# A change to a kernel

A Trainium2 kernel in Tile. Each change is traced through the code before it is run; then its result is given, and at the end why.

## The inputs

From the reference program:

~~~python
D_MODEL = 2048
BATCH = 1
SEQ = 512
DEPTH = 2
CHUNK = 64
Q_BLOCK = 128
N_A = DEPTH // 2
N_B = DEPTH - N_A
RWKV_HEAD = 64
RWKV_HEADS = D_MODEL // RWKV_HEAD
DECAY_LORA = max(32, int(round(1.8 * D_MODEL ** 0.5 / 32)) * 32)
AAA_LORA = max(32, int(round(1.8 * D_MODEL ** 0.5 / 32)) * 32)
GN_EPS = 64e-5
DIFF_HEADS = D_MODEL // 256
DIFF_HEAD_DIM = D_MODEL // DIFF_HEADS // 2
SUBLN_EPS = 1e-5
DEEPNORM_ALPHA = (2.0 * DEPTH) ** 0.25
DEEPNORM_BETA = (8.0 * DEPTH) ** -0.25
LN_EPS = 1e-5
kernel_name = "yoco_rwkv7_diffattn_deepnorm"
_drawn_inputs = setup_inputs
def setup_inputs(seed: int = 0) -> dict:
    key = jax.random.key(seed)
    ks = jax.random.split(key, 32)
    C, H, N, dh = D_MODEL, RWKV_HEADS, RWKV_HEAD, DIFF_HEAD_DIM
    f32 = jnp.float32
    nrm = lambda k, shape, s: jax.random.normal(k, shape, f32) * s
    return {
        "x": jax.random.normal(ks[0], (BATCH, SEQ, C), f32),
        "a_mu_proj": jax.random.uniform(ks[1], (N_A, 4, C), f32),
        "a_mu_lora": jax.random.uniform(ks[2], (N_A, 2, C), f32),
        "a_w_in": nrm(ks[3], (N_A, 4, C, C), C ** -0.5),
        "a_w0": jax.random.uniform(ks[4], (N_A, C), f32, -6.0, 0.0),
        "a_w1": nrm(ks[5], (N_A, C, DECAY_LORA), C ** -0.5),
        "a_w2": nrm(ks[6], (N_A, DECAY_LORA, C), 0.1 * DECAY_LORA ** -0.5),
        "a_a0": nrm(ks[7], (N_A, C), 0.5),
        "a_a1": nrm(ks[8], (N_A, C, AAA_LORA), C ** -0.5),
        "a_a2": nrm(ks[9], (N_A, AAA_LORA, C), 0.3 * AAA_LORA ** -0.5),
        "a_k_k": 0.85 + nrm(ks[10], (N_A, C), 0.05),
        "a_k_a": 1.0 + nrm(ks[11], (N_A, C), 0.05),
        "a_r_k": -0.04 + nrm(ks[12], (N_A, H, N), 0.1),
        "a_gn_g": 1.0 + nrm(ks[13], (N_A, C), 0.05),
        "a_gn_b": nrm(ks[14], (N_A, C), 0.01),
        "a_w_out": nrm(ks[15], (N_A, C, C), C ** -0.5 * DEEPNORM_BETA),
        "w_k_shared": nrm(ks[16], (C, C), C ** -0.5),
        "w_v_shared": nrm(ks[17], (C, C), C ** -0.5),
        "b_w_qg": nrm(ks[18], (N_B, C, 2 * C), C ** -0.5),
        "b_lambda": nrm(ks[19], (N_B, 4, dh), 0.1),
        "b_subln_g": 1.0 + nrm(ks[20], (N_B, 2 * dh), 0.05),
        "b_w_out": nrm(ks[21], (N_B, C, C), C ** -0.5 * DEEPNORM_BETA),
        "ln_g": 1.0 + nrm(ks[22], (DEPTH, C), 0.05),
        "ln_b": nrm(ks[23], (DEPTH, C), 0.01),
    }
def setup_inputs(seed=0):
    import zlib
    import numpy as np
    out = dict(_drawn_inputs(seed))
    spreads = {}
    factors = {'a_mu_lora': 5.817,
     'a_w1': 8.0,
     'a_w2': 8.0,
     'a_a1': 2.852,
     'a_a2': 2.835,
     'a_k_k': 7.453,
     'a_k_a': 6.206,
     'a_gn_g': 6.546,
     'a_gn_b': 25.435,
     'b_lambda': 8.0,
     'b_subln_g': 8.0,
     'ln_b': 3.693}
    for name, (base, spread) in spreads.items():
        noise = np.random.default_rng([zlib.crc32(name.encode()), seed]).standard_normal(out[name].shape)
        drawn = base * np.exp(spread * noise) if base else spread * noise
        out[name] = __import__('jax').numpy.asarray(drawn.astype(out[name].dtype))
    for name, factor in factors.items():
        out[name] = (out[name] * factor).astype(out[name].dtype)
    return out
~~~

## The kernel

This version passes the check below. Parts that the changes do not touch are left out, as marked.

~~~python
import math
from contextlib import ExitStack
import numpy as np
import concourse.bass as bass
import concourse.tile as tile
from concourse import mybir
from concourse._compat import with_exitstack
F32 = mybir.dt.float32
F32R = mybir.dt.float32r
I32 = mybir.dt.int32
AF = mybir.ActivationFunctionType
ALU = mybir.AluOpType
AX = mybir.AxisListType
PSUM = bass.MemoryType.PSUM
DRAM = bass.MemoryType.DRAM
P = 128
C = 2048
T = 512
NT = C // P
HALF = 8
L = 64
NCH = T // L
NPAIR = NT
GRP = 4
LORA = 96
K0 = math.exp(-0.5)
ALPHA = (2.0 * 2) ** 0.25
LN_EPS = 1e-5
GN_EPS = 64e-5
SUBLN_EPS = 1e-5
NH = 8
WL = 3
DH = 128
SCALE = DH ** -0.5
LAM_INIT = 0.8 - 0.6 * math.exp(-0.3 * 1)
RSQRT_SEED = float(0x5F1FFFF9)
RS_C = -0.703952253 * 0.375
C_ID, C_ONE, C_OB, C_CEN, C_LE, C_LT, C_HS, C_Q, C_SC, C_DIST = 0, 128, 256, 384, 512, 576, 640, 642, 646, 1158
N_DIST = 128 + 256 + 384 + 512
N_CONST = C_DIST + N_DIST
VECS = ["mu0", "mu1", "mu2", "mu3", "ml0", "ml1", "w0", "a0", "kk", "ka", "rk", "gg", "gb", "lg0", "lg1", "lb0", "lb1"]
def const_table():
    t = np.zeros((P, N_CONST), np.float32)
    i = np.arange(P)
    same = (i[:, None] // L == i[None, :] // L).astype(np.float32)
    t[:, C_ID:C_ID + P] = np.eye(P)
    t[:, C_ONE:C_ONE + P] = 1.0
    t[:, C_OB:C_OB + P] = same
    t[:, C_CEN:C_CEN + P] = np.eye(P) - same / L
    j = (i % L)[:, None]
    s = np.arange(L)[None, :]
    t[:, C_LE:C_LE + L] = j <= s
    t[:, C_LT:C_LT + L] = j < s
    t[:, C_HS] = i < L
    t[:, C_HS + 1] = i >= L
    t[:, C_Q:C_Q + 4] = i[:, None] // (L // 2) == np.arange(4)[None, :]
    t[:, C_SC:C_SC + T] = (np.arange(T) % L != 0)[None, :]
    o = C_DIST
    for b in range(4):
        n = (b + 1) * P
        tq = b * P + i[:, None]
        tk = np.arange(n)[None, :]
        d = np.abs(tq - tk).astype(np.float32)
        d[(tk // L) > (tq // L)] = 1e30
        t[:, o:o + n] = d
        o += n
    return t
class Fill:
    def __init__(self):
        self.t, self.jobs = 0, []
    def add(self, job, delay=0):
        self.jobs.append([self.t + delay, job])
    def tick(self):
        self.t += 1
        for j in list(self.jobs):
            if j[0] <= self.t:
                try:
                    j[0] = self.t + next(j[1])
                except StopIteration:
                    self.jobs.remove(j)
    def drain(self):
        while self.jobs:
            self.tick()
@with_exitstack
def trunk(ctx, tc, xT, wts, vecs, wa1, wa2, lamb, subg, consts, outT):
    nc = tc.nc
    V, S, G = nc.vector, nc.scalar, nc.gpsimd
    fill = Fill()
    def mm(*args, **kw):
        tc.keep_in_program_order(nc.tensor.matmul(*args, **kw))
    def transpose(*args):
        tc.keep_in_program_order(nc.tensor.transpose(*args))
    def dma(dst, src):
        tc.keep_in_program_order(nc.sync.dma_start(dst, src))
    def dma_x(dst, src):
        tc.keep_in_program_order(G.dma_start(dst, src))
    const = ctx.enter_context(tc.tile_pool(name="const", bufs=1))
    dram = ctx.enter_context(tc.tile_pool(name="dram", bufs=1, space=DRAM))
    wp = ctx.enter_context(tc.tile_pool(name="wp", bufs=2))
    xa = ctx.enter_context(tc.tile_pool(name="xa", bufs=NT))
    ps_mm = ctx.enter_context(tc.tile_pool(name="ps_mm", bufs=2, space=PSUM))
    cst = const.tile([P, C_SC], F32, name="cst")
    ident = cst[:, C_ID:C_ID + P]
    ones = cst[:, C_ONE:C_ONE + P]
    onesb = cst[:, C_OB:C_OB + P]
    cen = cst[:, C_CEN:C_CEN + P]
    m_le = cst[:, C_LE:C_LE + L]
    m_lt = cst[:, C_LT:C_LT + L]
    hsel = cst[:, C_HS:C_HS + 2]
    quad = cst[:, C_Q:C_Q + 4]
    vec = const.tile([P, len(VECS), NT], F32, name="vec")
    def vcol(name, m):
        k = VECS.index(name)
        return vec[:, k, m:m + 1]
    blocks = [(wts[f"in{i}"], m) for i in range(4) for m in range(NT)] + [(wts["oa"], m) for m in range(NT)]
    order = []
    for h in range(NH):
        order += [(h, kind, e) for kind in ("kvqg" if h < NH - 2 else "kvq") for e in range(2)]
    order += [(h, "g", e) for h in (NH - 2, NH - 1) for e in range(2)]
    blocks += [(wts[kind], 2 * h + e) for h, kind, e in order]
    blocks += [(wts["ob"], m) for m in range(NT)]
    paired = [i * NT for i in range(4)] + [5 * NT]
    QT = 4
    quarters = []
    for b in range(len(blocks)):
        if b in paired:
            quarters += [(b + e, q) for q in range(4) for e in range(2)]
        elif b - 1 not in paired:
            quarters += [(b, q) for q in range(4)]
    halves = [(b, q // 2) for b, q in quarters if q % 2 == 0]
    raws, wparts, place = {}, {}, {bq: i for i, bq in enumerate(quarters)}
    loaded, pieces = [0], []
    def w_load(first=False):
        if loaded[0] < len(halves):
            b, hf = halves[loaded[0]]
            loaded[0] += 1
            w, m = blocks[b]
            raws[b, hf] = wp.tile([P, HALF, P], F32, tag="wraw", name="wraw", bufs=WL)
            if first:
                pieces.extend((raws[b, hf][:, k:k + QT], w[m, :, hf * HALF + k:hf * HALF + k + QT, :])
                              for k in range(0, HALF, QT))
            else:
                S.dma_start(raws[b, hf], w[m, :, hf * HALF:(hf + 1) * HALF, :])
    def w_split(i):
        if i < len(quarters):
            b, q = quarters[i]
            k = q % 2 * QT
            raw = raws[b, q // 2][:, k:k + QT]
            hi = wp.tile([P, QT, P], F32R, tag="whi", name="whi", bufs=3)
            lo = wp.tile([P, QT, P], F32R, tag="wlo", name="wlo", bufs=3)
            S.copy(hi, raw)
            V.tensor_sub(lo, raw, hi.bitcast(F32))
            wparts[b, q] = (hi, lo)
            if q % 2:
                w_load()
    at = [0]
    def step(ps, b, kt, xparts):
        k = kt % QT
        if k == 0:
            w_split(place[b, kt // QT] + 2)
        hi, lo = wparts[b, kt // QT]
        xh, xl = xparts[kt]
        mm(ps, lhsT=hi[:, k, :], rhs=xh, start=(kt == 0), stop=False)
        mm(ps, lhsT=hi[:, k, :], rhs=xl, start=False, stop=False)
        mm(ps, lhsT=lo[:, k, :], rhs=xh, start=False, stop=(kt == NT - 1))
    def product(xparts, after=None):
        ps = ps_mm.tile([P, T], F32, tag="mm", name="mm")
        for kt in range(NT):
            step(ps, at[0], kt, xparts)
            if after is not None:
                after(kt)
            fill.tick()
        at[0] += 1
        return ps
    def products(xparts, n, begin, end, make=None, after=None):
        first = 0
        if at[0] in paired:
            pss = [ps_mm.tile([P, T], F32, tag="mm", name="mm") for _ in range(2)]
            for e in range(2):
                begin(e)
            for kt in range(NT + 1):
                if make is not None:
                    make()
                if kt < NT:
                    step(pss[0], at[0], kt, xparts)
                    fill.tick()
                if kt == NT - 1:
                    end(0, pss[0])
                if kt:
                    step(pss[1], at[0] + 1, kt - 1, xparts)
                    fill.tick()
            end(1, pss[1])
            at[0] += 2
            first = 2
        for p in range(first, n):
            begin(p)
            end(p, product(xparts, after if p == n - 1 else None))
    def split(src, pool):
        hi = pool.tile([P, T], F32R, tag="xh", name="xh")
        lo = pool.tile([P, T], F32R, tag="xl", name="xl")
        S.copy(hi, src)
        V.tensor_sub(lo, src, hi.bitcast(F32))
        return hi, lo
    def rsqrt(src, pool, shape, tag, bufs=2, act=False):
        def t(n):
            return pool.tile(shape, F32, tag=tag + n, name="nr" + n, bufs=bufs)
        def square(dst, y, scale):
            if act:
                S.activation(dst, y, AF.Square, scale=scale)
            else:
                V.scalar_tensor_tensor(dst, y, scale * scale, y, ALU.mult, ALU.mult)
        y, u = t("y"), t("u")
        V.tensor_scalar(y.bitcast(I32), src.bitcast(I32), -0.5, RSQRT_SEED, ALU.mult, ALU.add)
        square(u, y, 1.0)
        V.tensor_mul(u, u, src)
        V.scalar_tensor_tensor(y, u, -2.38924456, y, ALU.add, ALU.mult)
        square(u, y, 0.703952253)
        V.tensor_mul(u, u, src)
        V.scalar_tensor_tensor(u, u, -10.0 / 3.0, u, ALU.add, ALU.mult)
        V.scalar_tensor_tensor(y, u, 5.0, y, ALU.add, ALU.mult)
        return y
    def x_tile(m, first=False):
        xt = (p0 if first else pm).tile([P, T + 1], F32, tag="xin", name="xin", bufs=4 if first else 3)
        (dma if first else dma_x)(xt, xT[m])
        return xt
    def mix(xt, i, m, on_pool):
        sc, mu = omu[:, i, m:m + 1], vec[:, i, m:m + 1]
        xp = xt[:, 0:T]
        t = pm.tile([P, T], F32, tag="xm", name="xm", bufs=3)
        S.mul(t, xt[:, 1:T + 1], sc)
        if on_pool:
            G.tensor_scalar(xp, xp, mu, 0.0, ALU.mult, ALU.add)
            G.tensor_add(t, t, xp)
        else:
            V.scalar_tensor_tensor(t, xp, mu, t, ALU.mult, ALU.add)
        return t
    class Mixed:
        def __init__(self, i, every=2):
            self.i, self.every, self.parts, self.x = i, every, [], []
        def make(self):
            m = len(self.parts)
            while len(self.x) < min(m + 4, NT):
                self.x.append(x_tile(len(self.x), self.i == 0))
            lo = xa.tile([P, T], F32R, tag="xl", name="xl")
            hi = xa.tile([P, T], F32R, tag="xh", name="xh")
            raw = mix(self.x[m], self.i, m, m > 1 and m % 2 == 1 if self.i == 0 else m % 3 == 2)
            S.copy(hi, raw)
            V.tensor_sub(lo, raw, hi.bitcast(F32))
            self.parts.append((hi, lo))
        def early(self, kt):
            if kt % self.every == 0:
                self.make()
        def late(self):
            if len(self.parts) < NT:
                self.make()
    def dtile(name, shape):
        return dram.tile(shape, F32, name=name)
    def dtiles(name, shape):
        return [dtile(f"{name}{p}", shape) for p in range(NPAIR)]
    d_r, d_y = (dtiles(n, [P, T]) for n in ("d_r", "d_y"))
    d_ar = dtiles("d_ar", [P, 2, T])
# ... lines 262 to 264 left out
    NSYS = GRP * 2 * NCH
# ... lines 266 to 272 left out
    HEADS = ((0, lo_), (1, hi_))
    done = set()
    def until(*keys):
        while not all(k in done for k in keys):
            yield 1
    def ch(t):
        return t.rearrange("p (c t) -> p c t", t=L)
    def over(m, shape):
        return m.rearrange("p (o t) -> p o t", o=1).broadcast_to(shape)
    ctxM = ExitStack()
    pm = ctxM.enter_context(tc.tile_pool(name="pm", bufs=1))
    ctx1 = ExitStack()
    pl1 = ctx1.enter_context(tc.tile_pool(name="pl1", bufs=1))
    ps_b = [ctx1.enter_context(tc.tile_pool(name="ps_k", bufs=6, space=PSUM))]
    def big():
        return ps_b[0].tile([P, T], F32, tag="big", name="big")
    h_w, h_a = [], []
    warm = pl1.tile([P, 1], F32, name="warm")
    G.memset(warm, 0.0)
    S.activation(warm, warm, AF.Tanh)
    scm = pl1.tile([P, T], F32, name="scm")
    ctx0 = ExitStack()
    p0 = ctx0.enter_context(tc.tile_pool(name="p0", bufs=1))
    w2t = {}
    def load_w2(p):
        w2s = pl1.tile([LORA, 2, P], F32, tag="w2s", name="w2s", bufs=2)
        dma(w2s, wa2[:, :, p * P:(p + 1) * P])
        w2t[p] = w2s
    def parts(src, pool, shape, tag, bufs):
        hi = pool.tile(shape, F32R, tag=tag + "h", name="hi", bufs=bufs)
        lo = pool.tile(shape, F32R, tag=tag + "l", name="lo", bufs=bufs)
        S.copy(hi, src)
        V.tensor_sub(lo, src, hi.bitcast(F32))
        return hi, lo
    def mm3(ps, a, b, start=True, stop=True):
        mm(ps, lhsT=a[0], rhs=b[0], start=start, stop=False)
        mm(ps, lhsT=a[0], rhs=b[1], start=False, stop=False)
        mm(ps, lhsT=a[1], rhs=b[0], start=False, stop=stop)
    def low_rank():
        def load(m):
            raw = p0.tile([P, 2, 2, LORA], F32, tag="w1", name="w1r", bufs=1)
            dma(raw, wa1[:, m:m + 2])
            return raw
        dma(scm, consts[:, C_SC:C_SC + T])
        ahead = load(0)
        yield 4
        ps_w = big()
        ps_a = big()
        xt = x_tile(0, True)
        yield 3
        last = None
        for m in range(NT + 1):
            if m < NT:
                if m % 2 == 0:
                    raw, ahead = ahead, load(m + 2) if m + 2 < NT else None
                    wh, wl = parts(raw, p0, [P, 2, 2, LORA], "w1", 2)
                w = [(wh[:, m % 2, i], wl[:, m % 2, i]) for i in range(2)]
                tw = parts(mix(xt, 4, m, False), p0, [P, T], "xl", 4)
                ta = parts(mix(xt, 5, m, True), p0, [P, T], "xl", 4)
                if m + 1 < NT:
                    xt = x_tile(m + 1, True)
                last, now = (m, w, tw, ta), last
                yield 4
            else:
                now = last
            if now is not None:
                m_, w, tw, ta = now
                mm3(ps_w[:LORA], w[0], tw, m_ == 0, m_ == NT - 1)
                yield 1
                mm3(ps_a[:LORA], w[1], ta, m_ == 0, m_ == NT - 1)
            yield 4
        t = pm.tile([P, T], F32, tag="xm", name="xm", bufs=3)
        S.activation(t[:LORA], ps_w[:LORA], AF.Tanh)
        h_w.extend(parts(t[:LORA], pl1, [LORA, T], "hw", 1))
        h_a.extend(parts(ps_a[:LORA], pl1, [LORA, T], "ha", 1))
        done.add("lora")
    def store_r(p, rs):
        yield 3
        dma(d_r[p], rs)
        done.add(("r", p))
    xr = Mixed(0)
    for j in range(WL):
        w_load(True)
    for j in (0, 2, 1, 3):
        xr.x.append(x_tile(len(xr.x), True))
        dma(*pieces[j])
        if j == 0:
# ... lines 360 to 362 left out
    omu = const.tile([P, 6, NT], F32, name="omu")
    V.tensor_scalar(omu, vec[:, 0:6], -1.0, 1.0, ALU.mult, ALU.add)
    der = const.tile([P, 4, NT], F32, name="der")
# ... lines 366 to 369 left out
    xr.make()
    w_split(0)
    w_split(1)
    xr.make()
    xr.make()
    xk = Mixed(1)
    dma(cst, consts[:, :C_SC])
    fill.add(low_rank(), 34)
    def begin_r(p):
        if p == NPAIR - 2:
            load_w2(0)
    def end_r(p, ps):
        rs = p0.tile([P, T], F32, tag="rs", name="rs", bufs=2)
        S.copy(rs, ps)
        fill.add(store_r(p, rs))
    products(xr.parts, NPAIR, begin_r, end_r, xr.late, xk.early)
    while "lora" not in done or ("r", NPAIR - 1) not in done:
        fill.tick()
    ctx0.close()
    p1 = ctx1.enter_context(tc.tile_pool(name="p1", bufs=1))
    ctxI = ExitStack()
    inv = ctxI.enter_context(tc.tile_pool(name="inv", bufs=1, side="right"))
    bda = inv.tile([P, 4, P], F32, name="bda")
    bdx2 = inv.tile([P, 4, P], F32, name="bdx2")
    bd1 = [p1.tile([P, NCH, P], F32, name=f"bd1{i}") for i in range(2)]
    for t_ in bd1:
        G.memset(t_, 0.0)
    def t1(name, bufs=1):
        return p1.tile([P, T], F32, tag=name, name=name, bufs=bufs)
    pre = {}
    def decay(p):
        rt = t1("rt", 2)
        dma(rt, d_r[p])
        w2h, w2l = parts(w2t.pop(p), pl1, [LORA, 2, P], "w2", 1)
        yield 2
        if p + 1 < NPAIR:
            load_w2(p + 1)
        pw = big()
        mm3(pw, (w2h[:, 0], w2l[:, 0]), h_w)
        sg = t1("sg")
        S.activation(sg, pw, AF.Tanh, scale=0.5, bias=der[:, 0, p:p + 1])
        V.tensor_scalar(sg, sg, 0.5, 0.5, ALU.mult, ALU.add)
        cs = t1("cs")
        V.tensor_tensor_scan(cs, scm, sg, 0.0, ALU.mult, ALU.add)
        gx = p1.tile([P, NCH, L + 1], F32, tag="gx", name="gx", bufs=2)
        G.memset(gx[:, :, 0:1], 1.0)
        S.activation(gx[:, :, 1:L + 1], ch(cs), AF.Exp, scale=-K0)
        gi = t1("gi", 2)
        S.activation(gi, cs, AF.Exp, scale=K0)
        yield 3
        pa = big()
        mm3(pa, (w2h[:, 1], w2l[:, 1]), h_a)
        ta = t1("ta", 2)
        S.activation(ta, pa, AF.Tanh, scale=0.5, bias=der[:, 1, p:p + 1])
        kp = t1("kp", 2)
        S.activation(kp, ta, AF.Identity, scale=der[:, 2, p:p + 1], bias=der[:, 3, p:p + 1])
        AR = p1.tile([P, 2, T], F32, tag="AR1", name="AR1", bufs=2)
        V.tensor_mul(ch(AR[:, 1]), ch(rt), gx[:, :, 1:L + 1])
        kz = p1.tile([P, 2 * T + NCH], F32, tag="kz", name="kz", bufs=2)
        V.tensor_copy(kz[:, 2 * T:], gx[:, :, L:L + 1].rearrange("p c o -> p (c o)"))
        pre[p] = (rt, gx, gi, ta, kp, AR, kz)
    def phase1(p, ks):
        rt, gx, gi, ta, kp, AR, kz = pre.pop(p)
        sq = t1("sq")
        S.activation(sq, ks, AF.Square, scale=vcol("kk", p))
        V.tensor_mul(kp, ks, kp)
        yield 2
        pn = big()
        for b in range(4):
            mm(pn[:, 2 * b:2 * b + 2], lhsT=sq[:, b * P:(b + 1) * P], rhs=hsel, start=True, stop=True)
        nv = p1.tile([P, 8], F32, tag="nv", name="nv", bufs=2)
        rb = p1.tile([P, 8, L], F32, tag="rb", name="rb")
        with tc.high_priority():
            V.tensor_scalar_max(nv, pn[:, 0:8], 1e-24)
            rn = rsqrt(nv, p1, [P, 8], "n8")
            S.mul(rb, rn.rearrange("p (b o) -> p b o", o=1).broadcast_to([P, 8, L]), RS_C)
        V.scalar_tensor_tensor(kz[:, T:2 * T], rt, vcol("rk", p), kp, ALU.mult, ALU.mult)
        yield 7 if p < NPAIR - 2 else 10
        bd = bd1[p % 2]
        pi = big()
        for b in range(4):
            transpose(pi[:, b * P:(b + 1) * P], rb[:, 2 * b:2 * b + 2, :].rearrange("p a b -> p (a b)"), ident)
        kk = t1("kkn")
        V.scalar_tensor_tensor(kk, ks, vcol("kk", p), pi, ALU.mult, ALU.mult)
        V.tensor_mul(ch(AR[:, 0]), ch(kk), gx[:, :, 0:L])
        V.scalar_tensor_tensor(kk, ta, 1.0, kk, ALU.add, ALU.mult)
        for h, r in HEADS:
            V.scalar_tensor_tensor(bd[r, :, h * L:(h + 1) * L], ch(kk[r]), 0.5, ch(gi[r]), ALU.mult, ALU.mult)
        yield 7 if p < NPAIR - 2 else 10
        V.tensor_mul(kz[:, 0:T], kp, gi)
        dma(d_ar[p], AR)
        yield 1
        ab = p1.tile([P, 2, NCH, L], F32, tag="ab", name="ab", bufs=2)
        for q in range(2):
            cq = slice(q * 4, q * 4 + 4)
            pab = big()
            for i in range(4):
                c = q * 4 + i
                mm(pab[:, i * P:(i + 1) * P], lhsT=bd[:, c, :], rhs=AR[:, :, c * L:(c + 1) * L], start=True, stop=True)
            pv = pab.rearrange("p (c two t) -> p c two t", two=2, t=L)
            S.copy(ab[:, 0, cq], pv[:, :, 0])
            V.tensor_tensor(ab[:, 1, cq], pv[:, :, 1], over(m_le, [P, 4, L]), ALU.mult)
            yield 2
        dma(d_kz[p], kz)
        dma(d_be[p], bd)
        yield 3
        dma(d_rb[p], ab[:, 1])
        g, pl = p // GRP, p % GRP
        for h, r in HEADS:
            s0 = (pl * 2 + h) * NCH
            dma(d_au[g][s0:s0 + NCH].rearrange("c j t -> j c t"), ab[h * L:h * L + H2, 0])
            dma(d_ad[g][s0:s0 + NCH].rearrange("c j t -> j c t"), ab[h * L + H2:(h + 1) * L, 0, :, H2:L])
        done.add(("p1", p))
    NS = 4
    def solve(g):
        yield from until(("p1", g * GRP + GRP - 1))
        yield 6
        z = inv.tile([P, H2, H2], F32, tag="z", name="z")
        at_ = inv.tile([P, H2, H2], F32, tag="at", name="at")
# ... lines 489 to 493 left out
        for j in range(H2 - 1):
            n = j + 1
            ni = H2 - 1 - j
            tm = inv.tile([P, 256], F32, tag="tm", name="tm")
# ... lines 498 to 502 left out
        zt = inv.tile([P, H2, H2], F32, tag="at", name="zt")
# ... lines 504 to 509 left out
    def join(g):
        yield from until(("inv", g))
        yield 6
        def sets(ap):
            return ap.rearrange("(e s) j t -> (s j) e t", s=4)
        def diagonal(dst, src):
            G.tensor_tensor(dst.rearrange("p e (s t) -> p e s t", t=H2),
                            src.rearrange("p e (o t) -> p e o t", o=1).broadcast_to([P, NS, 4, H2]),
                            quad.rearrange("p (a s b) -> p a s b", a=1, b=1).broadcast_to([P, NS, 4, H2]), ALU.mult)
        def small(name):
            return inv.tile([P, NS, H2], F32, tag=name, name=name)
# ... lines 521 to 545 left out
    def each_group(f):
        for g in range(NPAIR // GRP):
            yield from f(g)
# ... lines 549 to 551 left out
    def begin_k(p):
        fill.add(decay(p), (8, 16, 9)[p] if p < 3 else 0)
    def end_k(p, ps):
        ks = t1("ks", 2)
        S.copy(ks, ps)
        fill.add(phase1(p, ks))
    products(xk.parts, NPAIR, begin_k, end_k, xk.late, xv_.early)
    ctx2 = ExitStack()
    p2 = None
    fixed, vts, lds, sts = {}, {}, {}, {}
    def open_p2():
        nonlocal p2, ps_u, ps_y
        ctx1.close()
        p2 = ctx2.enter_context(tc.tile_pool(name="p2", bufs=2, reuse_waits="tile"))
        ps_b[0] = ctx2.enter_context(tc.tile_pool(name="ps_b", bufs=3, space=PSUM))
        ps_u = ctx2.enter_context(tc.tile_pool(name="ps_u", bufs=2, space=PSUM))
        ps_y = ctx2.enter_context(tc.tile_pool(name="ps_y", bufs=1, space=PSUM))
        for nm in ("K", "X"):
            fixed[nm] = p2.tile([P, NCH, P], F32, name=f"bd{nm}", bufs=1)
            G.memset(fixed[nm], 0.0)
        for i in range(2):
            fixed[i] = p2.tile([P, 2, NCH, P], F32, name=f"qs{i}", bufs=1)
            G.memset(fixed[i], 0.0)
    ps_u = ps_y = None
    def load_b(p):
        yield from until(("p1", p))
        B = p2.tile([P, NCH, P], F32, tag="B", name="B", bufs=1)
        dma(B, d_be[p])
        lds[p] = [B]
    def load_k(p):
        for h, r in HEADS:
            dma(fixed["K"][r, :, (1 - h) * L:(2 - h) * L], ch(d_kz[p][r, 0:T]))
        yield 0
    def load_ar(p):
        AR = p2.tile([P, 2, T], F32, tag="AR", name="AR", bufs=1)
        dma(AR, d_ar[p])
        lds[p].append(AR)
        done.add(("ar", p))
        yield 0
    def load_x(p):
        yield from until(("x", p))
        X = fixed["X"]
        g, pl = p // GRP, p % GRP
        R = sts[p]["R"]
        bz = p2.tile([P, T], F32, tag="bz", name="bz", bufs=1)
        gls = p2.tile([P, NCH], F32, tag="gls", name="gls", bufs=3)
# ... lines 598 to 607 left out
    def start_loads(p, delay=0):
        for f in (load_b, load_ar, load_k):
            fill.add(f(p), delay)
    def phase2(p):
# ... lines 612 to 614 left out
        (B, AR), vt = lds.pop(p), vts.pop(p)
        R = p2.tile([P, NCH, 2, L], F32, tag="R", name="R", bufs=1)
        st = sts[p] = dict(R=R)
        fill.add(load_x(p), 2)
        K, X, Q = fixed["K"], fixed["X"], fixed[p % 2]
        LAR = p2.tile([P, 2, 2, NCH, L], F32, tag="LAR", name="LAR")
        W = p2.tile([P, 2, NCH, 2, L], F32, tag="W", name="W")
# ... lines 622 to 650 left out
        if more:
            fill.add(load_ar(p + 1), 3)
        pt = big()
        for c in range(NCH):
            cs = slice(c * L, (c + 1) * L)
            for h, r in ((0, hi_), (1, lo_)):
                mm(pt[r, cs], lhsT=vt[:, cs], rhs=cen[:, h * L:(h + 1) * L], start=True, stop=True)
            if c % 4 == 3:
                cq = slice(c - 3, c + 1)
                ptv = pt.rearrange("p (c o t) -> p c o t", t=L, o=1)[:, cq]
                S.copy(W[hi_, 0, cq], ptv[hi_].broadcast_to([L, 4, 2, L]))
                S.copy(W[lo_, 1, cq], ptv[lo_].broadcast_to([L, 4, 2, L]))
                yield 1
        for q in range(2):
            cq = slice(q * 4, q * 4 + 4)
            pt = big()
            for i in range(4):
                transpose(pt[:, i * P:(i + 1) * P], K[:, q * 4 + i, :], ident)
            ptv = pt.rearrange("p (c t) -> p c t", t=P)
            S.copy(Q[hi_, 0, cq, 0:L], ptv[hi_, :, 0:L])
            S.copy(Q[lo_, 1, cq, 0:L], ptv[lo_, :, L:P])
            yield 1
        if more:
            fill.add(load_k(p + 1), 3)
        yield from until(("ldx", p))
        for q in range(2):
            cq = slice(q * 4, q * 4 + 4)
            px = big()
            for i in range(4):
                c = q * 4 + i
                mm(px[:, i * P:(i + 1) * P], lhsT=X[:, c, :], rhs=R[:, c].rearrange("p a t -> p (a t)"), start=True, stop=True)
                if i == 1:
                    yield 1
            pxv = px.rearrange("p (c t) -> p c t", t=P)
            S.mul(Q[lo_, 0, cq], pxv[lo_], -1.0)
            S.mul(Q[hi_, 1, cq], pxv[hi_], -1.0)
            yield 1
        pb_ = big()
        mm(pb_, lhsT=onesb, rhs=st["bz"], start=True, stop=True)
        bv = p2.tile([P, T], F32, tag="bv", name="bv")
        V.tensor_mul(bv, vt, pb_)
        st.update(W=W, Q=Q, bv=bv, LAR=LAR)
        yield 1
        done.add(("p2", p))
    def phases2():
        yield 8
        for p in range(NPAIR):
            yield from phase2(p)
    def chains():
        for p in range(NPAIR):
            yield from until(("p2", p))
            yield from chain(p)
            fill.add(post(p), 1)
    def chain(p):
        st = sts[p]
        W, LAR, Q, gls = st["W"], st["LAR"], st["Q"], st["gls"]
        py = ps_y.tile([P, T], F32, tag="y", name="y")
        for c in range(NCH):
            pu = ps_u.tile([P, T], F32, tag="u", name="u")
            for h, r in HEADS:
                mm(pu[r, 0:L], lhsT=LAR[:, h, 0, c], rhs=W[:, h, c, 0], start=True, stop=True)
            with tc.high_priority():
                S.copy(W[lo_, 0, c, 1], pu[lo_, 0:L])
                S.copy(W[hi_, 1, c, 1], pu[hi_, 0:L])
            cs = slice(c * L, (c + 1) * L)
            gl = gls[:, c:c + 1]
            if c + 1 < NCH:
                nl = p2.tile([P, L], F32, tag="nl", name="nl")
# ... lines 719 to 721 left out
            if c + 1 < NCH:
                pm_ = ps_u.tile([P, T], F32, tag="u", name="u")
                for h, r in HEADS:
                    mm(pm_[r, 0:L], lhsT=Q[:, h, c, 0:L], rhs=W[:, h, c, 1], start=True, stop=True)
                with tc.high_priority():
                    for h, r in HEADS:
                        V.scalar_tensor_tensor(W[r, h, c + 1, 0], pm_[r, 0:L], gl[r], nl[r], ALU.mult, ALU.add)
            for h, r in HEADS:
                mm(py[r, cs], lhsT=W[:, h, c, 0], rhs=LAR[:, h, 1, c], start=True, stop=False)
                mm(py[r, cs], lhsT=W[:, h, c, 1], rhs=Q[:, h, c, L:P], start=False, stop=True)
            yield 1
        ys = p2.tile([P, T], F32, tag="ys", name="ys", bufs=1)
        S.copy(ys, py)
        st["ys"] = ys
        y2 = p2.tile([P, T], F32, tag="y2", name="y2", bufs=1)
        S.activation(y2, py, AF.Square)
        st["y2"] = y2
        done.add(("chain", p))
    def post(p):
        st = sts.pop(p)
        ys, y2, bv = st["ys"], st["y2"], st["bv"]
        yield 1
        pv = big()
        mm(pv, lhsT=onesb, rhs=y2, start=True, stop=True)
        V.tensor_scalar(y2, pv, 1.0 / L, GN_EPS, ALU.mult, ALU.add)
        rs = rsqrt(y2, p2, [P, T], "ng", 1, True)
        V.scalar_tensor_tensor(ys, ys, RS_C, rs, ALU.mult, ALU.mult)
        V.scalar_tensor_tensor(bv, ys, vcol("gg", p), bv, ALU.mult, ALU.add)
        yield 10
        dma(d_y[p], bv)
        done.add(("y", p))
    xg = Mixed(3)
    def begin_v(p):
        if p == 2:
            while ("p1", NPAIR - 1) not in done:
                fill.tick()
            open_p2()
            start_loads(0)
            fill.add(phases2())
            fill.add(chains())
    def end_v(p, ps):
        vts[p] = pm.tile([P, T], F32, tag="vt", name="vt", bufs=3)
        S.copy(vts[p], ps)
        done.add(("v", p))
    products(xv_.parts, NPAIR, begin_v, end_v, xv_.late, xg.early)
    while ("solve", NPAIR // GRP - 1) not in done:
        fill.tick()
    ctxI.close()
    ctxG = ExitStack()
    pg = ctxG.enter_context(tc.tile_pool(name="pg", bufs=2, side="right", reuse_waits="tile"))
    xb = None
    ths, oparts = {}, []
    def gates():
        for p in range(NPAIR):
            yield from until("xb", ("th", p))
            th = ths.pop(p)
            y = pg.tile([P, T], F32, tag="yl", name="yl")
            dma(y, d_y[p])
            yield 3
            V.scalar_tensor_tensor(y, y, vcol("gb", p), th, ALU.add, ALU.mult)
            hi = xb.tile([P, T], F32R, tag="xh", name="xh")
            lo = xb.tile([P, T], F32R, tag="xl", name="xl")
# ... lines 784 to 788 left out
    GL = 4
    def begin_g(p):
        nonlocal xb
        if p == GL:
            while ("y", NPAIR - 1) not in done:
                fill.tick()
            ctx2.close()
            ctxM.close()
            xb = ctx.enter_context(tc.tile_pool(name="xb", bufs=NT, reuse_waits="tile"))
            done.add("xb")
    def end_g(p, ps):
        th = pg.tile([P, T], F32, tag="th", name="th", bufs=GL + 1)
        S.activation(th, ps, AF.Tanh, scale=0.5)
        V.scalar_tensor_tensor(th, th, 1.0, ps, ALU.add, ALU.mult)
        ths[p] = th
        done.add(("th", p))
# ... lines 805 to 807 left out
    class Norm:
        def __init__(self, pool, psum):
            self.pool, self.psum, self.z, self.d_sb = pool, psum, [], None
        def t(self, tag, bufs=1):
            return self.pool.tile([P, T], F32, tag=tag, name=tag, bufs=bufs)
        def add(self, zt, m):
            if m == 0:
                pss = self.psum.tile([P, T], F32, tag="st", name="st")
                mm(pss, lhsT=ones, rhs=zt, start=True, stop=True)
                self.s = self.t("lns")
                S.mul(self.s, pss, 1.0 / P)
                V.tensor_sub(zt, zt, self.s)
                self.a1, self.a2 = zt, self.t("lna2")
                S.activation(self.a2, zt, AF.Square)
            elif m < NT - 1:
                q = self.t("lnq", 2)
                S.activation(q, zt, AF.Square)
                if m == 1:
                    a1 = self.t("lna1")
                    G.tensor_add(a1, self.a1, zt)
                    self.a1 = a1
                else:
                    G.tensor_add(self.a1, self.a1, zt)
                V.tensor_add(self.a2, self.a2, q)
            self.z.append(zt)
            if m == NT - 2:
                fill.add(self.sums(), 9)
        def c(self, n):
            return self.pool.tile([P, 4], F32, tag="lc" + n, name="lc" + n, bufs=1)
        def sums(self):
            pt = self.token_sums(self.a1, self.a2)
            self.mean, self.var = self.c("m"), self.c("v")
            V.tensor_scalar_mul(self.mean, pt[:, 0:4], 1.0 / C)
            V.tensor_scalar(self.var, pt[:, 4:8], 1.0 / C, LN_EPS, ALU.mult, ALU.add)
            yield 0
        def token_sums(self, *srcs):
            pt = self.psum.tile([P, T], F32, tag="st", name="st")
            for i, src in enumerate(srcs):
                for b in range(4):
                    mm(pt[:, i * 4 + b:i * 4 + b + 1], lhsT=src[:, b * P:(b + 1) * P], rhs=ones[:, 0:1],
                       start=True, stop=True)
            return pt
        def finish(self):
            last = self.z[-1]
            sq = self.t("lnq", 2)
            S.activation(sq, last, AF.Square)
            pt = self.token_sums(last, sq)
            mean, var, sq4 = self.mean, self.var, self.c("s")
            V.scalar_tensor_tensor(mean, pt[:, 0:4], 1.0 / C, mean, ALU.mult, ALU.add)
            V.scalar_tensor_tensor(var, pt[:, 4:8], 1.0 / C, var, ALU.mult, ALU.add)
            V.tensor_mul(sq4, mean, mean)
            V.tensor_sub(var, var, sq4)
            q = rsqrt(var, self.pool, [P, 4], "nl", 1)
            V.scalar_tensor_tensor(mean, mean, RS_C, q, ALU.mult, ALU.mult)
            out = []
            for i, src in enumerate((mean, q)):
                wide = self.t(f"lw{i}")
                v3 = wide.rearrange("p (b t) -> p b t", t=P)
                b3 = src.rearrange("p (b o) -> p b o", o=1).broadcast_to([P, 4, P])
                if i == 0:
                    S.copy(v3, b3)
                else:
                    V.tensor_scalar_mul(v3, b3, RS_C)
                po = self.psum.tile([P, T], F32, tag=f"so{i}", name="so", bufs=1)
                for b in range(4):
                    transpose(po[:, b * P:(b + 1) * P], wide[:, b * P:(b + 1) * P], ident)
                out.append(po)
            self.d, self.q = out
        def apply(self, out, z, bias, gain, ngain, on_pool):
            if on_pool:
                if self.d_sb is None:
                    self.d_sb = self.t("lnd")
                    S.copy(self.d_sb, self.d)
                tc.keep_in_program_order(V.tensor_mul(out, z, self.q))
                G.tensor_sub(out, out, self.d_sb)
                S.activation(out, out, AF.Identity, scale=gain, bias=bias)
            else:
                e = self.t("lne", 4)
                S.activation(e, self.d, AF.Identity, scale=ngain, bias=bias)
                tc.keep_in_program_order(V.tensor_mul(out, z, self.q))
                tc.keep_in_program_order(V.scalar_tensor_tensor(out, out, gain, e, ALU.mult, ALU.add))
    ctxL = ExitStack()
    pl_ = ctxL.enter_context(tc.tile_pool(name="pl", bufs=2, reuse_waits="tile"))
    ps_l = ctxL.enter_context(tc.tile_pool(name="ps_l", bufs=2, space=PSUM))
    ln = Norm(pl_, ps_l)
    lt = const.tile([P, 4], F32, name="lt")
    dma(lt, lamb)
    sgt = const.tile([P, 2], F32, name="sgt")
    dma(sgt, subg)
    nlam = const.tile([P, 1], F32, name="nlam")
    def lam():
        V.tensor_scalar_mul(sgt, sgt, 0.5 * (1.0 - LAM_INIT) * RS_C)
        lp = const.tile([P, 2], F32, name="lp")
        V.tensor_mul(lp[:, 0:1], lt[:, 0:1], lt[:, 1:2])
        V.tensor_mul(lp[:, 1:2], lt[:, 2:3], lt[:, 3:4])
        yield 8
        plm = ps_l.tile([P, T], F32, tag="st", name="st")
        mm(plm[:, 0:2], lhsT=ones, rhs=lp, start=True, stop=True)
        S.activation(lp, plm[:, 0:2], AF.Exp)
        V.tensor_sub(nlam, lp[:, 1:2], lp[:, 0:1])
        V.tensor_scalar_add(nlam, nlam, -LAM_INIT)
    fill.add(lam(), 32)
    ngain = const.tile([P, 2, NT], F32, name="ngain")
    k = VECS.index("lg0")
    V.tensor_scalar_mul(ngain, vec[:, k:k + 2], -1.0)
    def resid1(m):
        xt = pl_.tile([P, T], F32, tag="xin", name="xin", bufs=3)
        dma_x(xt, xT[m][:, 1:T + 1])
        yield 6
        if m:
            S.mul(xt, xt, ALPHA)
            G.tensor_sub(xt, xt, ln.s)
        res[m] = xt
    res = {}
    def end_oa(m, ps):
        zf = xa.tile([P, T], F32, tag="xl", name="zt")
        if m == 0:
            V.scalar_tensor_tensor(zf, res[m], ALPHA, ps, ALU.mult, ALU.add)
        else:
            V.tensor_add(zf, res[m], ps)
        ln.add(zf, m)
    products(oparts, NT, lambda m: fill.add(resid1(m), 2), end_oa)
    ln.finish()
    x1 = []
    for m in range(NT):
        t = pl_.tile([P, T], F32, tag="x1t", name="x1t", bufs=6)
        ln.apply(t, ln.z[m], vcol("lb0", m), vcol("lg0", m), ngain[:, 0, m:m + 1], m > 0)
        x1.append(split(t, xa))
    ctxL.close()
    ctxB = ExitStack()
    pb = ctxB.enter_context(tc.tile_pool(name="pb", bufs=2, reuse_waits="tile"))
    ps_s = ctxB.enter_context(tc.tile_pool(name="ps_s", bufs=2, space=PSUM))
    ps_t = ctxB.enter_context(tc.tile_pool(name="ps_t", bufs=2, space=PSUM))
    ps_o = ctxB.enter_context(tc.tile_pool(name="ps_o", bufs=2, space=PSUM))
    dist = pb.tile([P, N_DIST], F32, name="dist", bufs=1)
    dma(dist, consts[:, C_DIST:C_DIST + N_DIST])
    heads = {}
    oparts2 = []
    def attention(h):
        hd = heads[h]
        bias = dist
        ratio = 2.0 ** (-8.0 / NH)
        G.tensor_scalar_mul(bias, dist, -ratio if h == 0 else ratio)
        osb = pb.tile([P, 4, 2 * DH], F32, tag="osb", name="osb", bufs=2)
        ssq = pb.tile([P, 4], F32, tag="ssq", name="ssq")
        vtm = pb.tile([P, 4, 2, P], F32, tag="vtm", name="vtm", bufs=1)
        yield 2
        for e in range(2):
            pt = ps_t.tile([P, T], F32, tag="t", name="t")
            for b in range(4):
                transpose(pt[:, b * P:(b + 1) * P], hd["v"][e][:, b * P:(b + 1) * P], ident)
            S.copy(vtm[:, :, e, :], pt.rearrange("p (b t) -> p b t", t=P))
            yield 1
        done.add(("vtm", h))
        def block(b, off):
            n = (b + 1) * P
            pj, zj = [], []
            for j in range(2):
                pss = ps_s.tile([P, T], F32, tag="s", name="s")
                mm(pss[:, :n], lhsT=hd["q"][j][:, b * P:(b + 1) * P], rhs=hd["k"][j][:, :n], start=True, stop=True)
                sc = pb.tile([P, T], F32, tag=f"sc{j}", name="sc")
                V.scalar_tensor_tensor(sc[:, :n], pss[:, :n], SCALE, bias[:, off:off + n], ALU.mult, ALU.add)
                mx = pb.tile([P, 1], F32, tag="mx", name="mx")
                V.tensor_reduce(mx, sc[:, :n], axis=AX.X, op=ALU.max, negate=True)
                zz = pb.tile([P, 1], F32, tag=f"zz{j}", name="zz")
                S.activation(sc[:, :n], sc[:, :n], AF.Exp, bias=mx, accum_out=zz)
# ... lines 974 to 981 left out
            pt = ps_t.tile([P, T], F32, tag="t", name="t")
            for e in range(b + 1):
                transpose(pt[:, e * P:(e + 1) * P], pj[0][:, e * P:(e + 1) * P], ident)
            at_ = pb.tile([P, T], F32, tag="at", name="at", bufs=1)
            S.copy(at_[:, :n], pt[:, :n])
            yield 3
            po = ps_o.tile([P, T], F32, tag="o", name="o")
# ... lines 989 to 1006 left out
        for e in range(2):
            pt = ps_o.tile([P, T], F32, tag="o", name="o")
# ... lines 1009 to 1015 left out
    def end_b(i, ps):
        h, kind, e = order[i]
        hd = heads.setdefault(h, {"k": [], "v": [], "q": [], "gt": []})
        if kind == "g":
            th = pb.tile([P, T], F32, tag=f"gt{e}", name="gt", bufs=1)
            S.activation(th, ps, AF.Tanh, scale=0.5)
            V.scalar_tensor_tensor(th, th, 1.0, ps, ALU.add, ALU.mult)
            hd["gt"].append(th)
            if e == 1:
                done.add(("g", h))
        else:
            t = pb.tile([P, T], F32, tag=f"{kind}{e}", name=f"t{kind}", bufs=2 if kind != "v" else 1)
            S.copy(t, ps)
            hd[kind].append(t)
            if kind == "q" and e == 1:
                fill.add(attention(h))
    products(x1, len(order), lambda i: None, end_b)
    fill.drain()
    ctxB.close()
    pl_ = ctx.enter_context(tc.tile_pool(name="pl2", bufs=2, reuse_waits="tile"))
    ps_l = ctx.enter_context(tc.tile_pool(name="ps_l2", bufs=2, space=PSUM))
    ln = Norm(pl_, ps_l)
    res = {}
    def resid2(m):
        xh, xl = x1[m]
        r = pl_.tile([P, T], F32, tag="rs", name="rs", bufs=3)
        yield 6
        if m:
            V.scalar_tensor_tensor(r, xl.bitcast(F32), ALPHA, ln.s, ALU.mult, ALU.subtract)
        else:
            V.tensor_scalar_mul(r, xl.bitcast(F32), ALPHA)
        V.scalar_tensor_tensor(r, xh.bitcast(F32), ALPHA, r, ALU.mult, ALU.add)
        res[m] = r
    def end_ob(m, ps):
        zt = xa.tile([P, T], F32, tag="xl", name="zt")
        V.tensor_add(zt, res[m], ps)
        ln.add(zt, m)
    products(oparts2, NT, lambda m: fill.add(resid2(m), 2), end_ob)
    ln.finish()
    for m in range(NT):
        zt = ln.z[m]
        ln.apply(zt, zt, vcol("lb1", m), vcol("lg1", m), ngain[:, 1, m:m + 1], m % 3 != 0)
        dma(outT[m], zt)
def _layout(inp):
    a = {k: np.asarray(v) for k, v in inp.items()}
    def wt(w):
        return np.ascontiguousarray(w.reshape(NT, P, NT, P).transpose(2, 1, 0, 3))
    def cols(v):
        return v.reshape(NT, P).T
    d = {}
    xT = a["x"][0].T
    d["xT"] = np.ascontiguousarray(np.concatenate([np.zeros((C, 1), xT.dtype), xT], 1).reshape(NT, P, T + 1))
    for i in range(4):
        d[f"w_in{i}"] = wt(a["a_w_in"][0, i])
    d["w_oa"] = wt(a["a_w_out"][0])
    d["w_k"] = wt(a["w_k_shared"])
    d["w_v"] = wt(a["w_v_shared"])
    d["w_q"] = wt(a["b_w_qg"][0][:, :C])
    d["w_g"] = wt(a["b_w_qg"][0][:, C:])
    d["w_ob"] = wt(a["b_w_out"][0])
    vv = [a["a_mu_proj"][0, i] for i in range(4)] + [a["a_mu_lora"][0, i] for i in range(2)]
    vv += [a["a_w0"][0], a["a_a0"][0], a["a_k_k"][0], a["a_k_a"][0], a["a_r_k"][0].reshape(-1), a["a_gn_g"][0],
           a["a_gn_b"][0], a["ln_g"][0], a["ln_g"][1], a["ln_b"][0], a["ln_b"][1]]
    d["vecs"] = np.ascontiguousarray(np.stack([cols(v) for v in vv], 1))
    d["wa1"] = np.ascontiguousarray(np.stack([a[n][0].reshape(NT, P, LORA).transpose(1, 0, 2) for n in ("a_w1", "a_a1")], 2))
    d["wa2"] = np.ascontiguousarray(np.stack([a["a_w2"][0], a["a_a2"][0]], 1))
    d["lamb"] = np.ascontiguousarray(a["b_lambda"][0].T)
    d["subg"] = np.ascontiguousarray(a["b_subln_g"][0].reshape(2, P).T)
    d["consts"] = const_table()
    return d
def _build(tc, ap, outT):
    wts = {k[2:]: v for k, v in ap.items() if k.startswith("w_")}
    trunk(tc, ap["xT"], wts, ap["vecs"], ap["wa1"], ap["wa2"], ap["lamb"], ap["subg"], ap["consts"], outT)
def kernel(**inputs):
    import concourse.bacc as bacc
    from concourse.bass_utils import run_bass_kernel_spmd
    arrs = _layout(inputs)
    nc = bacc.Bacc("TRN2", target_bir_lowering=False, num_devices=1)
    ap = {k: nc.dram_tensor(f"in_{k}", v.shape, mybir.dt.from_np(v.dtype), kind="ExternalInput").ap()
          for k, v in arrs.items()}
    outT = nc.dram_tensor("outT", (NT, P, T), F32, kind="ExternalOutput").ap()
# ... lines 1097 to 1102 left out
~~~

## The check

Each version is built for the chip and then run in the instruction-level simulator with its race detector on. The run must end, and the outputs must be finite and agree with the reference within bounds. A version can fail by a data race, a semaphore race, a deadlock, NaN or inf, wrong values, a read of memory that it has not written, or a refusal by the build. The simulator fills memory that was never written with NaN and refuses most reads of bytes that still belong to an earlier tile. Tile gives a tile its slot at its first write; tiles of one tag take their slots in the order in which the code first writes them, while other ready work may be reordered; a deadlock over slots is found when the kernel is built.

## Change 1, to the kernel above

~~~diff
--- before.py
+++ after.py
@@ -35,7 +35,7 @@
 LAM_INIT = 0.8 - 0.6 * math.exp(-0.3 * 1)
 RSQRT_SEED = float(0x5F1FFFF9)
 RS_C = -0.703952253 * 0.375
-C_ID, C_ONE, C_OB, C_CEN, C_LE, C_LT, C_HS, C_Q, C_SC, C_DIST = 0, 128, 256, 384, 512, 576, 640, 642, 646, 1158
+C_ID, C_ONE, C_CEN, C_LE, C_LT, C_HS, C_Q, C_OB, C_SC, C_DIST = 0, 128, 256, 384, 448, 512, 514, 518, 646, 1158
 N_DIST = 128 + 256 + 384 + 512
 N_CONST = C_DIST + N_DIST
 VECS = ["mu0", "mu1", "mu2", "mu3", "ml0", "ml1", "w0", "a0", "kk", "ka", "rk", "gg", "gb", "lg0", "lg1", "lb0", "lb1"]
@@ -99,10 +99,10 @@
     wp = ctx.enter_context(tc.tile_pool(name="wp", bufs=2))
     xa = ctx.enter_context(tc.tile_pool(name="xa", bufs=NT))
     ps_mm = ctx.enter_context(tc.tile_pool(name="ps_mm", bufs=2, space=PSUM))
-    cst = const.tile([P, C_SC], F32, name="cst")
+    cst = const.tile([P, C_OB], F32, name="cst")
     ident = cst[:, C_ID:C_ID + P]
     ones = cst[:, C_ONE:C_ONE + P]
-    onesb = cst[:, C_OB:C_OB + P]
+    onesr = const.tile([P, P], F32R, name="onesr")
     cen = cst[:, C_CEN:C_CEN + P]
     m_le = cst[:, C_LE:C_LE + L]
     m_lt = cst[:, C_LT:C_LT + L]
@@ -220,7 +220,7 @@
         V.scalar_tensor_tensor(y, u, 5.0, y, ALU.add, ALU.mult)
         return y
     def x_tile(m, first=False):
-        xt = (p0 if first else pm).tile([P, T + 1], F32, tag="xin", name="xin", bufs=4 if first else 3)
+        xt = (p0 if first else pm).tile([P, T + 1], F32, tag="xin", name="xin", bufs=6 if first else 3)
         (dma if first else dma_x)(xt, xT[m])
         return xt
     def mix(xt, i, m, on_pool):
@@ -373,7 +373,10 @@
     xr.make()
     xr.make()
     xk = Mixed(1)
-    dma(cst, consts[:, :C_SC])
+    dma(cst, consts[:, :C_OB])
+    onesb = pl1.tile([P, P], F32, name="onesb")
+    dma(onesb, consts[:, C_OB:C_OB + P])
+    S.copy(onesr, onesb)
     fill.add(low_rank(), 34)
     def begin_r(p):
         if p == NPAIR - 2:
@@ -443,8 +446,16 @@
             V.tensor_scalar_max(nv, pn[:, 0:8], 1e-24)
             rn = rsqrt(nv, p1, [P, 8], "n8")
             S.mul(rb, rn.rearrange("p (b o) -> p b o", o=1).broadcast_to([P, 8, L]), RS_C)
-        V.scalar_tensor_tensor(kz[:, T:2 * T], rt, vcol("rk", p), kp, ALU.mult, ALU.mult)
+        V.scalar_tensor_tensor(rt, rt, vcol("rk", p), kp, ALU.mult, ALU.mult)
+        rkh = p1.tile([P, T], F32R, tag="kkn", name="rkh")
+        rkl = p1.tile([P, T], F32R, tag="sq", name="rkl")
+        S.copy(rkh, rt)
+        V.tensor_sub(rkl, rt, rkh.bitcast(F32))
         yield 7 if p < NPAIR - 2 else 10
+        po = big()
+        mm(po, lhsT=onesr, rhs=rkh, start=True, stop=False)
+        mm(po, lhsT=onesr, rhs=rkl, start=False, stop=True)
+        S.copy(kz[:, T:2 * T], po)
         bd = bd1[p % 2]
         pi = big()
         for b in range(4):
@@ -685,10 +696,8 @@
             S.mul(Q[lo_, 0, cq], pxv[lo_], -1.0)
             S.mul(Q[hi_, 1, cq], pxv[hi_], -1.0)
             yield 1
-        pb_ = big()
-        mm(pb_, lhsT=onesb, rhs=st["bz"], start=True, stop=True)
         bv = p2.tile([P, T], F32, tag="bv", name="bv")
-        V.tensor_mul(bv, vt, pb_)
+        V.tensor_mul(bv, vt, st["bz"])
         st.update(W=W, Q=Q, bv=bv, LAR=LAR)
         yield 1
         done.add(("p2", p))
@@ -741,8 +750,14 @@
         st = sts.pop(p)
         ys, y2, bv = st["ys"], st["y2"], st["bv"]
         yield 1
+        hi = p2.tile([P, T], F32R, tag="ngy", name="hi", bufs=1)
+        lo = p2.tile([P, T], F32R, tag="ngu", name="lo", bufs=1)
+        S.copy(hi, y2)
+        V.tensor_sub(lo, y2, hi.bitcast(F32))
+        yield 3
         pv = big()
-        mm(pv, lhsT=onesb, rhs=y2, start=True, stop=True)
+        mm(pv, lhsT=onesr, rhs=hi, start=True, stop=False)
+        mm(pv, lhsT=onesr, rhs=lo, start=False, stop=True)
         V.tensor_scalar(y2, pv, 1.0 / L, GN_EPS, ALU.mult, ALU.add)
         rs = rsqrt(y2, p2, [P, T], "ng", 1, True)
         V.scalar_tensor_tensor(ys, ys, RS_C, rs, ALU.mult, ALU.mult)
@@ -873,19 +888,23 @@
                     transpose(po[:, b * P:(b + 1) * P], wide[:, b * P:(b + 1) * P], ident)
                 out.append(po)
             self.d, self.q = out
-        def apply(self, out, z, bias, gain, ngain, on_pool):
-            if on_pool:
+        def scaled(self, out, m, pin=True):
+            i = V.tensor_mul(out, self.z[m], self.q)
+            if pin:
+                tc.keep_in_program_order(i)
+        def offset(self, bias, ngain):
+            e = self.t("lne", 4)
+            S.activation(e, self.d, AF.Identity, scale=ngain, bias=bias)
+            return e
+        def finished(self, out, bias, gain, e):
+            if e is not None:
+                tc.keep_in_program_order(V.scalar_tensor_tensor(out, out, gain, e, ALU.mult, ALU.add))
+            else:
                 if self.d_sb is None:
                     self.d_sb = self.t("lnd")
                     S.copy(self.d_sb, self.d)
-                tc.keep_in_program_order(V.tensor_mul(out, z, self.q))
                 G.tensor_sub(out, out, self.d_sb)
                 S.activation(out, out, AF.Identity, scale=gain, bias=bias)
-            else:
-                e = self.t("lne", 4)
-                S.activation(e, self.d, AF.Identity, scale=ngain, bias=bias)
-                tc.keep_in_program_order(V.tensor_mul(out, z, self.q))
-                tc.keep_in_program_order(V.scalar_tensor_tensor(out, out, gain, e, ALU.mult, ALU.add))
     ctxL = ExitStack()
     pl_ = ctxL.enter_context(tc.tile_pool(name="pl", bufs=2, reuse_waits="tile"))
     ps_l = ctxL.enter_context(tc.tile_pool(name="ps_l", bufs=2, space=PSUM))
@@ -928,11 +947,15 @@
         ln.add(zf, m)
     products(oparts, NT, lambda m: fill.add(resid1(m), 2), end_oa)
     ln.finish()
-    x1 = []
-    for m in range(NT):
-        t = pl_.tile([P, T], F32, tag="x1t", name="x1t", bufs=6)
-        ln.apply(t, ln.z[m], vcol("lb0", m), vcol("lg0", m), ngain[:, 0, m:m + 1], m > 0)
-        x1.append(split(t, xa))
+    x1, ts = [], []
+    for m in range(NT + 3):
+        if m < NT:
+            ts.append(pl_.tile([P, T], F32, tag="x1t", name="x1t", bufs=6))
+            ln.scaled(ts[m], m, True)
+            e = ln.offset(vcol("lb0", m), ngain[:, 0, m:m + 1]) if m == 0 else None
+            ln.finished(ts[m], vcol("lb0", m), vcol("lg0", m), e)
+        if m >= 3:
+            x1.append(split(ts[m - 3], xa))
     ctxL.close()
     ctxB = ExitStack()
     pb = ctxB.enter_context(tc.tile_pool(name="pb", bufs=2, reuse_waits="tile"))
@@ -1054,7 +1077,9 @@
     ln.finish()
     for m in range(NT):
         zt = ln.z[m]
-        ln.apply(zt, zt, vcol("lb1", m), vcol("lg1", m), ngain[:, 1, m:m + 1], m % 3 != 0)
+        e = ln.offset(vcol("lb1", m), ngain[:, 1, m:m + 1]) if m % 3 == 0 else None
+        ln.scaled(zt, m)
+        ln.finished(zt, vcol("lb1", m), vcol("lg1", m), e)
         dma(outT[m], zt)
 def _layout(inp):
     a = {k: np.asarray(v) for k, v in inp.items()}
~~~

### Trace

1. The diff, hunk by hunk.
 - Constants: `C_OB` moves to 518, and `C_CEN` to `C_Q` move down.
 - `cst` shrinks to `C_OB` columns. `onesr` [128,128] F32R joins `const`.
 - The p0 tag `xin` goes from 4 to 6 slots.
 - `onesb` becomes a pl1 tile with its own DMA, and `S.copy(onesr, onesb)` fills `onesr`.
 - phase1: `rt` is overwritten in place, `rkh`/`rkl` take tags `kkn`/`sq`, a `big()` tile `po` gets two matmuls, and ACT writes `kz[:, T:2T]`.
 - phase2: the `pb_` matmul goes, and `bv = vt * st["bz"]`.
 - post: `hi`/`lo` take tags `ngy`/`ngu`, `yield 3` is added, and two F32R matmuls replace one.
 - Norm: `apply` becomes `scaled`, `offset`, `finished`. The x1 loop delays `split` by 3, and the final loop is rewritten.

2. Columns: ID 0–127, ONE 128–255, CEN 256–383, LE 384–447, LT 448–511, HS 512–513, Q 514–517, OB 518–645, SC 646. The tuple has ten names and ten values, no ranges overlap, and `const_table` writes through the names. Every `cst` view ends by 518, which is its new width. `scm` still reads from `C_SC` = 646.

3. Who writes `onesb` and `onesr`? `dma(onesb, consts[:, C_OB:C_OB + P])` fills 128 columns, then `S.copy(onesr, onesb)`. Both are traced before any `products` call, so before phase1 and post. `onesr` sits in `const`, so `ctx1.close()` does not free it. Both printed later uses of `onesb` are replaced. Whether a left-out line names `onesb` cannot be told. Ones and zeros are exact under F32R rounding.

4. Space. In the first phase: const about 4.5 KB, wp 24576, xa 65536, pm 18444, pl1 14852, p0 with six `xin` 40472 (w1r 1536, w1h/l 6144, xl 16384, xin 12312, rs 4096). That is near 168 KB against about 208 KiB, so the two `xin` slots fit. In the p1 phase the growth is `onesb` only: `cst` loses 512 bytes and `onesr` takes 512. p1 comes to about 63808, and the sum without inv to about 191692, leaving about 21300 bytes. Printed inv tiles take 13312, and the `small` tiles are left out. The total cannot be formed; the growth there is 512 bytes.

5. phase1, `rt`. Does another read need the old value? `V.tensor_mul(ch(AR[:, 1]), ch(rt), ...)` is in `decay`, traced before `phase1(p)` pops `pre`. After the overwrite only `rkh` and `rkl` read it. `rt` has 2 slots. decay(p+2) starts about 16 ticks after phase1(p) begins, while the last read of rt(p) is at tick 2, so its slot release depends on nothing traced later.

6. Tags `kkn` and `sq`, one slot each. Within phase1(p): `sq` at tick 0, read by the `pn` matmuls at tick 2; then `rkl` takes its slot. `rkh` takes `kkn`. At tick 9 (12 for p ≥ 14, since the second yield becomes 10) the `po` matmuls read both, and only afterwards is `kk = t1("kkn")` written. `kk` is last read by the `bd` writes in that same segment. phase1(p+1) starts 16 ticks later. First-write order sq, rkl, sq, rkl and rkh, kk, rkh, kk therefore holds for p=0, a middle pair and p=15, and each release is traced before the next claim. No circular wait arises.

7. `po` operands: F32R stationary and F32R moving, written by `S.copy` and `V.tensor_sub` as rounded tiles. 512 fp32 columns are one bank. `start=True` then `start=False, stop=True` form one group in its own bank. The Trainium skill's PSUM page says a `first_mm` matmul clears the bank's bits over the written quadrants and a following one accumulates, so hi + lo sum correctly. `S.copy(kz[:, T:2*T], po)` is an ACT read of PSUM, which is allowed. `po` is one more of six `ps_k` slots (with two in `ps_mm`, eight banks), and its only reader follows it immediately.

8. Is `kz` complete before its store? The T:2T part is written at tick 9, the 0:T part at 16, the tail in `decay`; `dma(d_kz[p], kz)` comes later still. Tile tracks the ACT write as it tracked the former DVE one.

9. phase2. Previously `pb_` = block-ones × bz; now d_kz already holds the block sum, and `bv = vt * bz` is the same product. `bz` is read after `until(("ldx", p))`. How `load_x` fills it is left out; the printed former use took `st["bz"]` as a [128,512] matmul operand. The multiply has two SBUF inputs starting at partition 0. load_x(p+1) is added only at the start of phase2(p+1), after this read, so the single slot of `bz` is not claimed too early.

10. post, single-slot tiles. Does the extra `yield 3` let chain(p+1) claim `ys`/`y2` before post(p) has traced its reads? Let chain(p) end at tick τ. post starts at τ+1, writes hi/lo at τ+2, and runs `pv` and the last ys/y2 uses at τ+5. chain(p+1) at the earliest runs c=0 at τ, c=7 at τ+14, and writes `ys` at τ+16. Eleven ticks remain, so the release is already traced.

11. `ngy`/`ngu`: `rsqrt(y2, p2, [P, T], "ng", 1, True)` builds the same tags with one slot and the same shape. hi/lo are read by the two `pv` matmuls, which precede `V.tensor_scalar(y2, pv, ...)` and hence `y`/`u`. post(p+1) comes at least 16 ticks after post(p), against 3 between hi and y, so the sequences do not interleave. Values: hi + lo restores y2 before the sum.

12. `bv` has 2 slots, and `dma(d_y[p], bv)` moves from about τ+12 to τ+15. Can `bv` of p+2 be traced first and starve it? `chain` and the matmuls of `phase2` do not read `bv`, so a wait on that slot does not hold the PE operations post(p) needs. Products also deliver one `vt` per 16 ticks. The exact pacing of `phase2` is partly left out; no cycle follows from the printed lines.

13. x1 loop. m=0: ts[0], scaled, offset with `lne`, finished. m=1: `d_sb` created and copied, then the Pool subtract on SBUF only. m=3: split(ts[0]) into x1[0]. m=15: split(ts[12]); m=16..18: 13..15. That gives sixteen x1 entries in order. Four `x1t` tiles live at once against six slots; ts[6] waits for split(ts[0]), traced at m=3. split(0) needs an `xl` slot in `xa`, which z[0] gives up after `scaled(ts[0], 0)`, traced earlier. z[m] is read at iteration m and its slot is reused at m+3.

14. Pins: the V multiplies are pinned, and the fused op at m=0 follows its own multiply and `e`. `tensor_mul(out, z, q)` has one PSUM input, `q`. The PSUM page of the Trainium skill allows one.

15. Final loop: for m%3==0 `e` precedes `scaled` and is consumed in `finished`; otherwise `d_sb` is created at m=1. In place on `zt`, and `dma(outT[m], zt)` follows the last write. Gain and bias match the former arguments.

16. No fault is established. The riskiest new access is `rkh`/`rkl` in the single slots `kkn`/`sq`; `mm(po, lhsT=onesr, rhs=rkl, start=False, stop=True)`, traced before `kk` and before the next `sq`, closes it. What remains is the left-out inv space total and any unseen use of `onesb`. The forecast is a pass.

Verdict before the run: it passes the check (chance of passing: 90 in 100).

### Result

The version deadlocked.

~~~text
DeadlockException: Deadlock detected!
Tile z_4048 (needed by I-4052, InstMemset from kernel.py::502) is waiting for a slot of tag 'z' (without tag= or offset=, a tile's tag is its name) of pool 'inv' (bufs=1); all of that tag's slots are held by z_3065.
Tile gx_2490 (needed by I-2491, InstMemset from kernel.py::418) is waiting for a slot of tag 'gx' (without tag= or offset=, a tile's tag is its name) of pool 'p1' (bufs=2); all of that tag's slots are held by gx_2179, gx_2262.
Tile whi_2412 (needed by I-2414, InstTensorCopy from kernel.py::151) is waiting for a slot of tag 'whi' (without tag= or offset=, a tile's tag is its name) of pool 'wp' (bufs=3); all of that tag's slots are held by whi_2300, whi_2313, whi_2345.
Tile wraw_2416 (needed by I-2417, InstDMACopy from kernel.py::143) is waiting for a slot of tag 'wraw' (without tag= or offset=, a tile's tag is its name) of pool 'wp' (bufs=3); all of that tag's slots are held by wraw_2234, wraw_2271, wraw_2317.
Tile sq_2376 (needed by I-2377, InstActivation from kernel.py::437) is waiting for a slot of tag 'sq' (without tag= or offset=, a tile's tag is its name) of pool 'p1' (bufs=1); all of that tag's slots are held by rkl_2373.
Tile rkh_2405 (needed by I-2407, InstTensorCopy from kernel.py::452) is waiting for a slot of tag 'kkn' of pool 'p1' (bufs=1); all of that tag's slots are held by rkh_2372.
Tile hi_2555 (needed by I-2557, InstTensorCopy from kernel.py::304) is waiting for a slot of tag 'w2h' of pool 'pl1' (bufs=1); all of that tag's slots are held by hi_2454.
If the tiles on a line above must be live at the same time, raise bufs= for their tag or give some of them another tag.
  line 1122, in kernel: with tile.TileContext(nc, schedule_with_timeline_sim=True) as tc:
~~~

## Trying a fix

The message has `sq_2376` waiting for `rkl_2373`, and `rkh_2405` for `rkh_2372`. `products` handles the first two K blocks as a pair, so `end_k(1)` comes 2 ticks after `end_k(0)`, not 16. With `end_k(0)` at tick t, `phase1(0)` claims `rkh`/`rkl` at t+3, `phase1(1)` its `sq` in that same tick, and its pinned `pn` matmuls come at t+5. The `po` matmuls that release `rkl` come only at t+10, behind `pn` in PE order, and `pn` needs `sq_2376`: a cycle. The change set it off by holding borrowed tiles over `yield 7`. A repair must release them before the next pair claims; splitting after that yield does so without new space, while own tags would cost 4096 bytes or more.

~~~diff
--- before.py
+++ after.py
@@ -448,9 +448,9 @@
             S.mul(rb, rn.rearrange("p (b o) -> p b o", o=1).broadcast_to([P, 8, L]), RS_C)
         V.scalar_tensor_tensor(rt, rt, vcol("rk", p), kp, ALU.mult, ALU.mult)
+        yield 7 if p < NPAIR - 2 else 10
         rkh = p1.tile([P, T], F32R, tag="kkn", name="rkh")
         rkl = p1.tile([P, T], F32R, tag="sq", name="rkl")
         S.copy(rkh, rt)
         V.tensor_sub(rkl, rt, rkh.bitcast(F32))
-        yield 7 if p < NPAIR - 2 else 10
         po = big()
         mm(po, lhsT=onesr, rhs=rkh, start=True, stop=False)
~~~

The claims become `sq` at t+1 and t+3, `rkl` at t+10 and t+12; `kkn` goes `rkh`, `kk`, `rkh`, `kk`. Every holder's last reader is then traced before the next claim. `rt` is now last read at t+10, one tick before `decay(2)` claims its slot at t+11, so that holds narrowly. Space is unchanged. The remaining risk is a later fault in `post`, the norms or left-out lines that this deadlock hid. Chance of passing: 85 in 100.

The patched version passed the check.

The pass confirms that the cycle is gone and shows no second fault in this check; the only difference from the failing version is the place of one `yield`. The patched version was not run on a chip. The patch cures the fault, giving up the 7 or 10 ticks between the split and the `po` matmuls. "A repair must release them before the next pair claims" is too strong, and "4096 bytes or more" counts two tags: by the code, an own 2048-byte tag for `rkl` alone would also break the cycle.

## Why change 1 failed

The deciding rule is in the code and the tile allocator: a one-slot tile is released only after its last use, and matmuls pinned by `tc.keep_in_program_order` cannot pass each other. Before the change, pair 0's `pn` matmuls read `sq` at t+3, ahead of pair 1's claim, and each `kk` began and ended inside one segment. That protected both tags.

On a chip. The build stops while the instructions are being ordered, so no program exists and nothing reaches a chip.

The trace in hindsight. Step 6 went wrong: "phase1(p+1) starts 16 ticks later." That spacing was taken from `product` without running the paired branch of `products` for pairs 0 and 1. The order rkh, kk, rkh, kk is false there: the code traces sq, rkh, rkl, then the next sq, rkh, rkl, and only then the first kk. The claims "each release is traced before the next claim" and "No circular wait arises" fell with it.

Step 5 has a related miscount: `decay(2)`, added with delay 9 at t+2, starts at t+11, ten ticks after `phase1(0)` rather than 16. Its conclusion about `rt` still held for that pair in the failing version, where the last read was at t+3. In the patched version that read is at t+10, one tick ahead.

Step 16 pointed at the right tiles but closed the question with the same error: the `mm` that reads `rkl` is traced before the first `kk`, but not before the next `sq`. Step 12 repeats the spacing slip: xv starts at `at[0]` 32, also in `paired`, so the first two `vt` come two ticks apart, not 16.

Step 4 also leaves the two `ks` slots (4096 bytes) out of p1, which comes to about 67904, so about 17200 bytes remain before inv. The message names tag slots, not space, so this miscount did not cause the failure.

To carry over. When a change puts a tile that lives across a `yield` into a tag whose slots later instances of a coroutine reuse, take the smallest spacing between the instances that share a slot, here the paired branch of `products`. Then check whether anything that must be issued before the earlier tile's last use, such as a matmul pinned ahead of it, needs the slot which that use releases.
